# A change to a kernel

A Trainium2 kernel in Tile. Each change is traced through the code before it is run; then its result is given, and at the end why.

## The inputs

From the reference program:

~~~python
D_MODEL = 2048
BATCH = 1
SEQ = 256
DEPTH = 1
MEM_LEN = 256
D_FF = 256 * math.ceil(8 * D_MODEL / 3 / 256)
BRANCH_WIDTH = D_MODEL // 2
N_BRANCH = 3
CONV_WIDTH = BRANCH_WIDTH
CONV_K = 3
NSA_HEAD_DIM = 64
NSA_HEADS = BRANCH_WIDTH // NSA_HEAD_DIM
NSA_GROUPS = 4
NSA_HPG = NSA_HEADS // NSA_GROUPS
NSA_KV = NSA_GROUPS * NSA_HEAD_DIM
CMP_LEN = 32
CMP_STRIDE = 16
CMP_HIDDEN = 4 * NSA_HEAD_DIM
SLC_LEN = 64
SLC_TOP = 16
WIN = 512
Q_BLOCK = 128
MEM_HEADS = 4
MEM_HEAD_DIM = BRANCH_WIDTH // MEM_HEADS
EPS = 1e-6
NEG_INF = -1e30
FORCE_SCORE = 1e9
IN_SPLITS = (CONV_WIDTH, CONV_WIDTH, CONV_WIDTH,
             NSA_HEADS * NSA_HEAD_DIM,
             6 * NSA_KV,
             3 * NSA_HEADS,
             MEM_HEADS * MEM_HEAD_DIM,
             N_BRANCH * D_MODEL)
D_IN = sum(IN_SPLITS)
kernel_name = 'hybrid_conv_nsa_mem_macaron'
~~~

The reference program's inputs, by name, type and shape:

~~~text
x: float32 [1, 256, 2048]
mem: float32 [1, 256, 2048]
ffn1_norm: float32 [1, 2048]
ffn1_w_gate: float32 [1, 2048, 5632]
ffn1_w_up: float32 [1, 2048, 5632]
ffn1_w_down: float32 [1, 5632, 2048]
mix_norm: float32 [1, 2048]
mem_norm: float32 [1, 2048]
w_in: float32 [1, 2048, 12848]
conv_w: float32 [1, 3, 1024]
nsa_q_norm: float32 [1, 64]
nsa_kc_norm: float32 [1, 64]
nsa_ks_norm: float32 [1, 64]
nsa_kw_norm: float32 [1, 64]
cmp_pe_k: float32 [1, 32, 64]
cmp_w1_k: float32 [1, 2048, 256]
cmp_w2_k: float32 [1, 256, 64]
cmp_pe_v: float32 [1, 32, 64]
cmp_w1_v: float32 [1, 2048, 256]
cmp_w2_v: float32 [1, 256, 64]
w_mem_kv: float32 [1, 2048, 2048]
mem_q_norm: float32 [1, 256]
mem_k_norm: float32 [1, 256]
w_branch: float32 [1, 3, 1024, 2048]
w_o: float32 [1, 2048, 2048]
ffn2_norm: float32 [1, 2048]
ffn2_w_gate: float32 [1, 2048, 5632]
ffn2_w_up: float32 [1, 2048, 5632]
ffn2_w_down: float32 [1, 5632, 2048]
~~~

## The kernel

This version passes the check below. Parts that the changes do not touch are left out, as marked.

~~~python
from collections import deque
from contextlib import ExitStack
import numpy as np
import concourse.bass as bass
import concourse.tile as tile
# ... lines 6 to 11 stand in the diff
AX = mybir.AxisListType
P = 128
S = 256
KT = 16
D_MODEL = 2048
HID = 44
NQ = 4
HPQ = HID // NQ
CH = 8
EPS = 1e-6
# ... lines 22 to 24 left out
def order(group, late):
    out = []
    if late == "k":
        n = len(group[0])
        out = [(j, kts[i], i == 0, i == n - 1) for i in range(n) for j, kts in enumerate(group)]
    elif late:
        for j, kts in enumerate(group):
            out += [(j, k, i == 0, False) for i, k in enumerate(kts[:len(kts) - late])]
        for j, kts in enumerate(group):
            rest = kts[len(kts) - late:]
            out += [(j, k, False, i == late - 1) for i, k in enumerate(rest)]
    else:
        for j, kts in enumerate(group):
            out += [(j, k, i == 0, i == len(kts) - 1) for i, k in enumerate(kts)]
    return out
ALLK = list(range(KT))
def plan_mem():
    gs = [([("kv", f, ALLK) for f in range(4)], "k")]
    return gs + [([("kv", 2 * p, ALLK), ("kv", 2 * p + 1, ALLK)], 0) for p in range(2, 8)]
def plan_ffn():
    gs = []
    for q in range(NQ):
        for f in range(q * HPQ, (q + 1) * HPQ):
            gs.append(([("gate", f, ALLK), ("up", f, ALLK)], 2 if f == 0 else 0))
        ks = list(range(q * HPQ, (q + 1) * HPQ))
        for p in range(8):
            gs.append(([("down", 2 * p, ks), ("down", 2 * p + 1, ks)], 1 if p == 0 else 0))
    return gs
def plan_mix():
    gs = []
    for p in range(4):
        gs.append(([("qm", 2 * p, ALLK), ("qm", 2 * p + 1, ALLK)], 2 if p == 0 else 0))
    for i in range(0, 8, 2):
        gs.append(([("c", i, ALLK), ("u", i, ALLK)], 0))
        gs.append(([("c", i + 1, ALLK), ("u", i + 1, ALLK)], 0))
        gs.append(([("b", i, ALLK), ("b", i + 1, ALLK)], 0))
    for n in (0, 2, 4, None, 1, 3, 5):
        gs.append(([("ng", 0, ALLK)] if n is None else [("nkv", 2 * n, ALLK), ("nkv", 2 * n + 1, ALLK)], 0))
    for p in range(4):
        gs.append(([("nq", 2 * p, ALLK), ("nq", 2 * p + 1, ALLK)], 0))
    for br in (0, 2, 1):
        for d in range(KT):
            gs.append(([("gm%d" % br, d, ALLK), ("wb%d" % br, d, list(range(8)))], 0))
# ... lines 68 to 73 stand in the diff
NFIRST = 64
# ... lines 75 to 101 stand in the diff
        nc.scalar.activation(self.wh[:, :w], raw[:, :w], AF.Copy)
        nc.vector.tensor_tensor(self.wl[:, :w], raw[:, :w], self.wh[:, :w].bitcast(F32), op=ALU.subtract)
class Trunk:
    def __init__(self, ctx, tc, a):
        self.tc, self.nc, self.a = tc, tc.nc, a
        pool = lambda name, **k: ctx.enter_context(tc.tile_pool(name=name, **k))
        self.cp = pool("cp", bufs=1)
        self.xs = pool("xs", bufs=16)
        self.hp = pool("hp", bufs=16)
        self.wp = pool("wp", bufs=4)
        self.tp = pool("tp", bufs=2)
        self.sm = pool("sm", bufs=2)
        PS = bass.MemoryType.PSUM
        self.psw = pool("psw", bufs=2, space=PS)
        self.psa = pool("psa", bufs=1, space=PS)
        self.gains = self.cp.tile([P, NFIRST], F32, name="gains")
# ... lines 118 to 123 stand in the diff
        v = self.nc.vector
# ... lines 125 to 132 stand in the diff
        if lo >= NFIRST:
            src, lo, hi = self.par, lo - NFIRST, hi - NFIRST
        return src[:, lo:hi] if i is None else src[:, lo + i:lo + i + n]
    @property
    def ident(self):
        return self.p("ident")
    def spawn(self, gen):
        if self.step(gen):
            self.active.append(gen)
    @staticmethod
    def step(gen):
        return next(gen, StopIteration) is not StopIteration
    def tick(self):
        self.active = [g for g in self.active if self.step(g)]
        if self.queue:
            self.spawn(self.queue.popleft())
# ... lines 149 to 157 stand in the diff
            if before:
# ... lines 159 to 172 stand in the diff
        nc.vector.tensor_tensor(t[:, part], ps[:, part, :S], t[:, part], op=ALU.add)
        return t
    def split(self, src, pool=None, tag="h", scale=None):
        nc = self.nc
        h = (pool or self.hp).tile([P, 2, S], F32R, name=tag, tag=tag)
        if scale is None:
            nc.scalar.activation(h[:, 0, :], src, AF.Copy)
            nc.vector.tensor_tensor(h[:, 1, :], src, h[:, 0, :].bitcast(F32), op=ALU.subtract)
        else:
            nc.scalar.activation(h[:, 0, :], src, AF.Copy, scale=scale)
# ... lines 183 to 212 stand in the diff
            yield
            ps = self.psa.tile([P, 512], F32, name="prb", tag="pt", bufs=2)
            for tt in range(2):
                nc.tensor.transpose(ps[:, tt * P:(tt + 1) * P], r[:, tt:tt + 1].to_broadcast([P, P]), self.ident)
            nc.vector.tensor_copy(rb, ps[:, :S])
        return r, rb, side()
    def both(self, rb):
        return rb.unsqueeze(1).to_broadcast([P, 2, S])
    def head_scale(self, ps, out, r, width, post):
        nc = self.nc
        n = out.shape[2]
        rr = self.sm.tile([P, 2, 2], F32, name="rr", tag="rr")
        nc.vector.scalar_tensor_tensor(rr[:, 0, :], r, 1.0 / width, r, op0=ALU.mult, op1=ALU.mult)
        nc.vector.tensor_scalar(rr[:, 1, :], r, post, None, op0=ALU.mult)
        t = self.sm.tile([P, 2, n], F32, name="hs", tag="hs%d" % n)
# ... lines 228 to 245 stand in the diff
        ps = self.psa.tile([P, 512], F32, name="pstat", tag="pt", bufs=2)
        for tt in range(2):
            for j in range(2):
                c = 4 * tt + 2 * j
                nc.tensor.matmul(ps[:, c:c + 2], sq[:, j, tt * P:(tt + 1) * P], self.p("half"), start=True, stop=True)
        return ps[:, 0:8].rearrange("p (t o) -> p t o", t=2)
    def to_tokens(self, t, out):
        nc = self.nc
        ps = self.psa.tile([P, 512], F32, name="ptok", tag="pt", bufs=2)
        for tt in range(2):
            for j in range(2):
                c = (2 * tt + j) * P
                nc.tensor.transpose(ps[:, c:c + P], t[:, j, tt * P:(tt + 1) * P], self.ident)
        nc.scalar.activation(out, ps.rearrange("p (t j f) -> p t j f", t=2, j=2), AF.Copy)
    def ffn(self, stream, Xs, rb, xp, finish, ticks=0, tail=None):
        nc = self.nc
        plan = iter(plan_ffn())
        for q in range(NQ):
            H = {}
            for f in range(q * HPQ, (q + 1) * HPQ):
                t = self.evac(self.proj(stream, *next(plan), [Xs, Xs], ticks if f == 0 else 0))
                nc.vector.tensor_tensor(t, t, self.both(rb), op=ALU.mult)
                s = self.tp.tile([P, S], F32, name="s", tag="s", bufs=3)
                nc.scalar.activation(s, t[:, 0, :], AF.Silu)
# ... lines 270 to 292 stand in the diff
            nc.tensor.transpose(pb[:, tt * P:(tt + 1) * P], ck[:, tt, :].to_broadcast([P, P]), self.ident)
        for j in range(2):
            nc.vector.scalar_tensor_tensor(k[:, j, :], t[:, j, :], self.gg[:, 3 + j:4 + j], pb[:, :S],
                                           op0=ALU.mult, op1=ALU.mult)
    def values(self, t, rb, v):
        self.nc.vector.tensor_tensor(t, t, self.both(rb), op=ALU.mult)
        yield
# ... lines 300 to 322 stand in the diff
            if h == 2:
                for n in range(2):
                    self.spawn(self.mem_key(ts[n], n, r, km[n]))
            t = self.evac(ps)
            self.spawn(self.mem_key(t, h, r, km[h]) if h < 4 else self.values(t, rb, vm[h - 4]))
            if h < 6:
                for pr in (2 * h - 4, 2 * h - 3):
                    x = x1.tile([P, 2, S], F32, name="x1_%d" % pr)
                    nc.sync.dma_start(x, a["xT"][:, 2 * pr:2 * pr + 2, :])
                    if pr == 0:
                        self.norm_begin()
                    xp.append(x)
                    Xs += self.norm_pair(x, pr, "g1", self.xs, "xs")
            if h == 6:
                r1, rb1, side = self.norm_end()
# ... lines 338 to 346 stand in the diff
        for qt in range(2):
            for j in range(2):
                nc.tensor.matmul(ps[:, qt, :], qm[h][:, j, qt * P:(qt + 1) * P], km[h][:, j, :],
                                 start=j == 0, stop=j == 1)
# ... lines 351 to 357 stand in the diff
                                 accum_out=ssum[:, qt:qt + 1])
        f = self.sm.tile([P, 2], F32, name="f", tag="f")
        nc.vector.reciprocal(f, ssum)
        for qt in range(2):
            nc.vector.tensor_scalar(L[:, qt, :], L[:, qt, :], f[:, qt:qt + 1], None, op0=ALU.mult)
        yield
        pt = self.psa.tile([P, 2, S], F32, name="pt", tag="pt", bufs=2)
        for qt in range(2):
            for mt in range(2):
                nc.tensor.transpose(pt[:, mt, qt * P:(qt + 1) * P], L[:, qt, mt * P:(mt + 1) * P], self.ident)
        T = self.ap.tile([P, 2, S], F32, name="T", tag="T", bufs=2)
        nc.scalar.activation(T, pt, AF.Copy)
        yield
        o = self.psa.tile([P, 2, S], F32, name="o", tag="o")
        for j in range(2):
            for mt in range(2):
                nc.tensor.matmul(o[:, j, :], vm[h][:, mt, j, :], T[:, mt, :], start=mt == 0, stop=mt == 1)
        for j in range(2):
            out[2 * h + j] = self.split(o[:, j, :])
    def nsa_key(self, t, r, gain, out):
        nc = self.nc
# ... lines 379 to 385 stand in the diff
        pb = self.psa.tile([P, 512], F32, name="pckb", tag="pt", bufs=2)
        for j in range(2):
            for tt in range(2):
                nc.tensor.transpose(pb[:, j * S + tt * P:j * S + (tt + 1) * P],
                                    cw[:, tt, 2 * j:2 * j + 2, :].rearrange("p h d -> p (h d)"), self.ident)
        nc.vector.scalar_tensor_tensor(out, t, gain, pb.rearrange("p (j n) -> p j n", j=2), op0=ALU.mult, op1=ALU.mult)
# ... lines 392 to 398 stand in the diff
        yield
        pg = self.psa.tile([P, 2, S], F32, name="pg", tag="pt", bufs=2)
        for tt in range(2):
            nc.tensor.transpose(pg[:, tt, 0:P], t[:, 0, tt * P:(tt + 1) * P], self.ident)
        Gf = G.rearrange("p t h b -> p t (h b)")
        nc.scalar.activation(Gf, pg[:, :, 0:48], AF.Exp, scale=-1.0)
        nc.vector.tensor_scalar(Gf, Gf, 1.0, None, op0=ALU.add)
        nc.vector.reciprocal(Gf, Gf)
        nc.vector.tensor_tensor(G[:, :, :, 0], G[:, :, :, 0],
                                self.p("rowok").unsqueeze(2).to_broadcast([P, 2, 16]), op=ALU.mult)
    def compress(self, t, rb, kind, w1, finish):
        nc = self.nc
        nc.vector.tensor_tensor(t, t, self.both(rb), op=ALU.mult)
        E = self.ep.tile([P, 4, S], F32, name="E" + kind, tag="E")
        Ev = E.rearrange("p (a g) n -> p a g n", g=2)
        for g in range(2):
            nc.gpsimd.dma_start(Ev[0:64, :, g, :], t[64 * g:64 * g + 64, :, :])
            nc.gpsimd.dma_start(Ev[64:128, :, g, 0:S - 1], t[64 * g:64 * g + 64, :, 1:S])
        yield
        R = self.ep.tile([P, 16, 4, 15], F32, name="R" + kind, tag="R")
        E5 = E.rearrange("p g (m l o) -> p l g m o", l=8, o=2)
        for hf in range(2):
            pev = self.p("pe" + kind, 8 * hf, 8).unsqueeze(2).unsqueeze(3).to_broadcast([P, 8, 4, 15])
            nc.vector.tensor_tensor(R[:, 8 * hf:8 * hf + 8], E5[:, :, :, hf:hf + 15, 0], pev, op=ALU.add)
        ps = self.psa.tile([P, 2, S], F32, name="phid", tag="o")
        for f in range(2):
            w = self.ep.tile([P, KT, P], F32, name="w1", tag="w1")
            nc.sync.dma_start(w, w1[:, f])
            yield
            for k in ALLK:
                nc.tensor.matmul(ps[:, f, :60], w[:, k, :], R[:, k].rearrange("p g n -> p (g n)"),
                                 start=k == 0, stop=k == 15)
        hid = self.ap.tile([P, 2, 60], F32, name="hid", tag="hid", bufs=1)
        e = self.ap.tile([P, 2, 60], F32, name="hexp", tag="hexp", bufs=1)
        nc.scalar.activation(e, ps[:, :, :60], AF.Exp, scale=-1.0)
        nc.vector.tensor_scalar(e, e, 1.0, None, op0=ALU.add)
        nc.vector.reciprocal(e, e)
        nc.vector.tensor_tensor(hid, ps[:, :, :60], e, op=ALU.mult)
        yield
        yield from finish(hid.rearrange("p f (g n) -> p f g n", g=4))
    def comp_keys(self, hid, out):
        nc = self.nc
        ps = self.psa.tile([P, 512], F32, name="pkc", tag="pt", bufs=2)
        hv = hid.rearrange("p f (a g) n -> p f a g n", g=2)
        for g in range(2):
            for f in range(2):
# ... lines 445 to 459 stand in the diff
        ps = self.psa.tile([P, 4, 64], F32, name="pvc", tag="pt", bufs=2)
        for i in range(4):
            for g in range(4):
                for f in range(2):
                    nc.tensor.matmul(ps[32 * i:32 * i + 15, g, :], hid[:, f, g, :], self.p("w2v", 64 * f, 64),
                                     start=f == 0, stop=f == 1, tile_position=(0, 32 * i))
        for i in range(4):
            nc.vector.tensor_copy(out[32 * i:32 * i + 15, i], ps[32 * i:32 * i + 15])
        return
        yield
    def comp_attention(self, a, g, Q, CQ, kc, G, Pp, ptc):
        nc = self.nc
        ps = self.psa.tile([P, 512], F32, name="scc", tag="sc")
        pv = ps[:, :120].rearrange("p (t i n) -> p t i n", t=2, i=4)
        sl = slice(64 * g, 64 * g + 64)
        for i in range(4):
            for tt in range(2):
                nc.tensor.matmul(pv[:, tt, i, :], Q[2 * a + i // 2][sl, i % 2, tt * P:(tt + 1) * P], kc[sl, a, :],
                                 start=True, stop=True)
        shp = [P, 2, 4, 15]
        L = self.ap.tile(shp, F32, name="Lc", tag="Lc", bufs=2)
        nc.vector.tensor_tensor(L, pv, CQ[a][:, :, :, g].unsqueeze(3).to_broadcast(shp), op=ALU.mult)
        cm = self.p("cmask").rearrange("p (t n) -> p t n", t=2).unsqueeze(2).to_broadcast(shp)
        nc.vector.tensor_tensor(L, L, cm, op=ALU.min)
        m = self.sm.tile([P, 2, 4], F32, name="mc", tag="mc")
        nc.vector.tensor_reduce(m, L, axis=AX.X, op=ALU.max)
        nc.vector.tensor_tensor(L, L, m.unsqueeze(3).to_broadcast(shp), op=ALU.subtract)
        nc.scalar.activation(L, L, AF.Exp)
        s = self.sm.tile([P, 2, 4], F32, name="scm", tag="scm")
        nc.vector.tensor_reduce(s, L, axis=AX.X, op=ALU.add)
        nc.vector.reciprocal(s, s)
        h0 = 8 * a + 4 * g
        nc.vector.tensor_tensor(s, s, G[:, :, h0:h0 + 4, 0], op=ALU.mult)
        nc.vector.tensor_tensor(Pp[:, :, :, 0:15], L, s.unsqueeze(3).to_broadcast(shp), op=ALU.mult)
        yield
        pt = self.psa.tile([P, 512], F32, name="ptc", tag="pt", bufs=2)
        for tt in range(2):
            nc.tensor.transpose(pt[:, tt * P:(tt + 1) * P], Pp[:, tt].rearrange("p i n -> p (i n)"), self.ident)
        ptc[a, g] = self.yp.tile([P, S], F32, name="ptc%d%d" % (a, g), tag="ptc%d" % g)
        nc.vector.tensor_copy(ptc[a, g], pt[:, :S])
    def causal_unit(self, j, g, br, Q, CQ, k, v, G, begin, end):
        nc = self.nc
        a, i, jj = j // 4, j % 4, j % 2
        q, c = Q[j // 2], CQ[a]
        head = 8 * a + 4 * g + i
        sl = slice(64 * g, 64 * g + 64)
# ... lines 506 to 512 stand in the diff
        for qt, mk in ((0, self.p("mask", P, P)), (1, self.p("mask"))):
            nc.vector.scalar_tensor_tensor(L[:, cols[qt]], ps[:, cols[qt]], c[:, qt, i, g:g + 1], mk,
                                           op0=ALU.mult, op1=ALU.min)
        for qt in range(2):
            nc.vector.tensor_reduce(nm[:, qt:qt + 1], L[:, cols[qt]], axis=AX.X, op=ALU.max, negate=True)
        for qt in range(2):
            nc.scalar.activation(L[:, cols[qt]], L[:, cols[qt]], AF.Exp, bias=nm[:, qt:qt + 1],
# ... lines 520 to 522 left out
        nc.vector.tensor_tensor(f, f, G[:, :, head, br], op=ALU.mult)
        for qt in range(2):
            nc.vector.tensor_scalar(L[:, cols[qt]], L[:, cols[qt]], f[:, qt:qt + 1], None, op0=ALU.mult)
        yield
        pt = self.psa.tile([P, 512], F32, name="pt", tag="pt", bufs=2)
        for n in range(3):
            nc.tensor.transpose(pt[:, n * P:(n + 1) * P], L[:, n * P:(n + 1) * P], self.ident)
        T = self.ap.tile([P, 512], F32, name="T", tag="T", bufs=2)
        nc.scalar.activation(T[:, :3 * P], pt[:, :3 * P], AF.Copy)
        yield
# ... lines 533 to 536 left out
    def nsa_pair(self, j, Q, cq, kv, vcz, ptc, G, out):
        nc = self.nc
        state = {"o": None, "n": 0}
        def begin():
            if state["o"] is None:
                o = state["o"] = self.psa.tile([P, 512], F32, name="on", tag="o")
                for g in range(2):
                    nc.tensor.matmul(o[64 * g:64 * g + 64, 0:S], vcz[:, j % 4, 2 * (j // 4) + g, :], ptc[j // 4, g],
# ... lines 545 to 553 left out
    def run(self):
        nc, tc, a = self.nc, self.tc, self.a
        kvs = ExitStack()
        kvp = kvs.enter_context(tc.tile_pool(name="kvp", bufs=1))
        with tc.tile_pool(name="x1", bufs=1, side="right") as x1:
            km, vm, xp, Xs, rb = self.mem_kv(kvp, x1)
# ... lines 560 to 566 left out
            self.drain()
        Xs = Xn
        r, rb, side = self.norm_end()
        self.spawn(side)
        st = Stream(self, a["w_mix"], plan_mix())
        plan = iter(plan_mix())
# ... lines 573 to 584 left out
        self.queue.extend(self.mem_head(h, qm, cq, km, vm, Ym) for h in range(4))
        Yc = []
        for i0 in range(0, 8, 2):
            zs = []
            for i in (i0, i0 + 1):
                t = self.evac(self.proj(st, *next(plan), [Xs, Xs], 1))
                nc.vector.tensor_tensor(t, t, self.both(rb), op=ALU.mult)
                nc.vector.tensor_tensor(t[:, 0, :], t[:, 0, :], t[:, 1, :], op=ALU.mult)
                y = self.tp.tile([P, S], F32, name="yc", tag="s", bufs=3)
                w = lambda k: self.p("conv", 3 * i + k)
                nc.vector.tensor_scalar(y, t[:, 0, :], w(2), None, op0=ALU.mult)
                for k in (1, 0):
                    n = S - (2 - k)
                    nc.vector.scalar_tensor_tensor(y[:, 2 - k:], t[:, 0, :n], w(k), y[:, 2 - k:],
                                                   op0=ALU.mult, op1=ALU.add)
                zs.append(y)
            t = self.evac(self.proj(st, *next(plan), [Xs, Xs], 1))
            nc.vector.tensor_tensor(t, t, self.both(rb), op=ALU.mult)
            for j in range(2):
                nc.vector.tensor_tensor(zs[j], zs[j], t[:, j, :], op=ALU.mult)
                Yc.append(self.split(zs[j]))
        self.drain()
# ... lines 607 to 609 left out
        np_ = self.yp = npool.enter_context(tc.tile_pool(name="np", bufs=1))
        group = lambda ticks=2: self.evac(self.proj(st, *next(plan), [Xs, Xs], ticks))
        with tc.tile_pool(name="ep", bufs=1, side="right") as self.ep:
            vcz = np_.tile([P, 4, 4, 64], F32, name="vcz")
            nc.gpsimd.memset(vcz, 0.0)
# ... lines 615 to 620 left out
            kw = np_.tile([P, 2, S], F32, name="kw")
            vs = np_.tile([P, 2, 2, P], F32, name="vs")
            vw = np_.tile([P, 2, 2, P], F32, name="vw")
            self.spawn(self.compress(group(), rb, "k", a["w1k"], lambda hid: self.comp_keys(hid, kc)))
            self.spawn(self.nsa_key(group(), r, self.gg[:, 1:2], ks))
# ... lines 626 to 634 stand in the diff
            def queries():
                p = len(Q)
                q = np_.tile([P, 2, S], F32, name="nq%d" % p)
                self.evac(self.proj(st, *next(plan), [Xs, Xs], 2), t=q)
                if p % 2 == 0:
                    CQ.append(np_.tile([P, 2, 4, 2], F32, name="cq%d" % p))
                c = CQ[-1][:, :, 2 * (p % 2):2 * (p % 2) + 2, :].rearrange("p t i g -> p t (i g)")
                self.spawn(self.nsa_query(q, r, c))
# ... lines 643 to 653 stand in the diff
            for j in range(4 * ga, 4 * ga + 4):
                self.nsa_pair(j, Q, CQ, kv, vcz, ptc, G, Yn)
        queries()
        queries()
        merged = [mgp.tile([P, S], F32, name="mg%d" % d) for d in range(KT)]
        Mg = []
        for bi, Y in enumerate((Yc, Ym, Yn)):
            if bi == 2:
                self.drain()
            for d in range(KT):
                ticks = 0 if bi == 2 else 2 if d % 4 == 3 else 1
                t = self.evac(self.proj(st, *next(plan), [Xs, Y], ticks))
                nc.vector.tensor_tensor(t[:, 0, :], t[:, 0, :], rb, op=ALU.mult)
                s = self.tp.tile([P, S], F32, name="th", tag="s", bufs=3)
                nc.scalar.activation(s, t[:, 0, :], AF.Tanh, scale=0.5)
                dst = merged[d] if bi == 0 else s
                nc.vector.scalar_tensor_tensor(dst, s, 1.0, t[:, 1, :], op0=ALU.add, op1=ALU.mult)
                if bi:
                    nc.vector.tensor_tensor(merged[d], merged[d], s, op=ALU.add)
                if bi == 2:
                    Mg.append(self.split(merged[d], scale=0.5))
        mg.__exit__(None, None, None)
        npool.close()
        aps.close()
        with tc.tile_pool(name="x2", bufs=1, side="right") as x2p:
            Xs, xp = [], []
# ... lines 680 to 686 stand in the diff
                xp.append(x)
                Xs += self.norm_pair(x, pr, "g2", self.xs, "xs")
            r, rb, side = self.norm_end()
            self.spawn(side)
            def store(pr, x, part):
                nc.sync.dma_start(a["out"][:, 2 * pr + part.start:2 * pr + part.stop, :], x[:, part])
            self.ffn(Stream(self, a["w_ffn2"], plan_ffn()), Xs, rb, xp, store, ticks=4, tail=True)
# ... lines 694 to 710 stand in the diff
    sh = m.shape
    m = m.reshape(sh[:axis] + (2, 2, 4, 64) + sh[axis + 1:])
    return np.swapaxes(m, axis + 1, axis + 2).reshape(sh)
def _arrays(i):
    z = {k: np.asarray(v)[0] for k, v in i.items()}
    feat = lambda m: np.ascontiguousarray(m.T.reshape(KT, P, S).transpose(1, 0, 2))
# ... lines 717 to 725 left out
    hidden = lambda m: np.ascontiguousarray(m.reshape(KT, P, 2, P).transpose(1, 2, 0, 3))
    par = np.zeros((P, NPAR), np.float32)
    def put(name, m):
        lo, hi = PAR[name]
        par[:, lo:hi] = m.reshape(P, hi - lo)
    for name, src in (("g1", "ffn1_norm"), ("gmix", "mix_norm"), ("gmem", "mem_norm"), ("g2", "ffn2_norm")):
        put(name, z[src].reshape(KT, P).T)
    put("conv", z["conv_w"].reshape(3, 8, P).transpose(2, 1, 0))
    for name, src in (("nq", "nsa_q_norm"), ("nkc", "nsa_kc_norm"), ("nks", "nsa_ks_norm"), ("nkw", "nsa_kw_norm")):
        put(name, np.concatenate([z[src], z[src]]))
    put("pek", z["cmp_pe_k"].reshape(16, P).T)
    put("pev", z["cmp_pe_v"].reshape(16, P).T)
    put("mq", z["mem_q_norm"].reshape(2, P).T)
    put("mk", z["mem_k_norm"].reshape(2, P).T)
    put("w2k", z["cmp_w2_k"].reshape(2, P, 64).transpose(1, 0, 2))
    put("w2v", z["cmp_w2_v"].reshape(2, P, 64).transpose(1, 0, 2))
    q = np.arange(P)
    put("ident", np.eye(P, dtype=np.float32))
# ... lines 744 to 755 stand in the diff
            "w_ffn2": _pack(ffn(2), plan_ffn())}
def build(nc, shapes):
    a = {k: nc.dram_tensor(k, s, F32, kind="ExternalInput").ap() for k, s in shapes.items()}
    a["out"] = nc.dram_tensor("out_0_dram", (P, KT, S), F32, kind="ExternalOutput").ap()
    a["xspill"] = nc.dram_tensor("xspill", (P, KT, S), F32, kind="Internal").ap()
    with tile.TileContext(nc) as tc:
        kernel_body(tc, a)
def kernel(**inputs):
    import concourse.bacc as _bacc
    from concourse.bass_utils import run_bass_kernel_spmd as _run
# ... lines 766 to 770 left out
    return np.ascontiguousarray(got.transpose(2, 1, 0).reshape(1, S, D_MODEL))
~~~

## The check

Each version is built for the chip and then run in the instruction-level simulator with its race detector on. The run must end, and the outputs must be finite and agree with the reference within bounds. A version can fail by a data race, a semaphore race, a deadlock, NaN or inf, wrong values, a read of memory that it has not written, or a refusal by the build. The simulator fills memory that was never written with NaN and refuses most reads of bytes that still belong to an earlier tile. Tile gives a tile its slot at its first write; tiles of one tag take their slots in the order in which the code first writes them, while other ready work may be reordered; a deadlock over slots is found when the kernel is built.

## Change 1, to the kernel above

~~~diff
--- before.py
+++ after.py
@@ -6,6 +6,7 @@
 from concourse import mybir
 from concourse._compat import with_exitstack
 F32 = mybir.dt.float32
+BF16 = mybir.dt.bfloat16
 F32R = mybir.dt.float32r
 AF = mybir.ActivationFunctionType
 ALU = mybir.AluOpType
@@ -68,6 +69,13 @@
     for p in range(8):
         gs.append(([("wo", 2 * p, ALLK), ("wo", 2 * p + 1, ALLK)], 2 if p == 0 else 0))
     return gs
+def cuts(n, ramp=()):
+    out, at = [], 0
+    for w in ramp:
+        out.append((at, w))
+        at += w
+    return out + [(i, min(CH, n - i)) for i in range(at, n, CH)]
+RAMP = (2, 2, 4)
 def tiles_of(plan):
     return [(g[j][0], g[j][1], k) for g, late in plan for j, k, _, _ in order([m[2] for m in g], late)]
 PAR = {}
@@ -75,27 +83,29 @@
 _n = 0
 for _name, _w in (("g1", 16), ("gmix", 16), ("gmem", 16), ("g2", 16), ("conv", 24), ("nq", 1), ("nkc", 1), ("nks", 1),
                   ("nkw", 1), ("pek", 16), ("pev", 16), ("mq", 2), ("mk", 2), ("w2k", 128), ("w2v", 128),
-                  ("ident", 128), ("mask", 256), ("ones", 2), ("half", 2), ("block", 128), ("cmask", 30), ("rowok", 2)):
+                  ("ident", 128), ("mask", 256), ("ones", 2), ("half", 2), ("cmask", 30), ("rowok", 2)):
     PAR[_name] = (_n, _n + _w)
     _n += _w
 NPAR = _n
 class Stream:
-    def __init__(self, K, ap, plan):
+    def __init__(self, K, ap, plan, ramp=()):
         self.K, self.ap, self.want, self.i = K, ap, tiles_of(plan), 0
+        self.cuts = deque(cuts(len(self.want), ramp))
+        self.at, self.n = 0, 0
     def next(self, what):
         assert self.want[self.i] == what, (self.want[self.i], what)
-        c, o = divmod(self.i, CH)
-        if o == 0:
-            self.fetch(c)
+        if self.i == self.at + self.n:
+            self.fetch()
+        o = self.i - self.at
         self.i += 1
         s = slice(o * P, (o + 1) * P)
         return self.wh[:, s], self.wl[:, s]
-    def fetch(self, c):
+    def fetch(self):
         K, nc = self.K, self.K.nc
-        n = min(CH, len(self.want) - c * CH)
-        w = n * P
+        self.at, self.n = self.cuts.popleft()
+        w = self.n * P
         raw = K.wp.tile([P, CH * P], F32, name="wraw", tag="wraw", bufs=4)
-        src = bass.AP(tensor=self.ap.tensor, offset=self.ap.offset + c * CH * P * P, ap=[[w, P], [1, w]])
+        src = bass.AP(tensor=self.ap.tensor, offset=self.ap.offset + self.at * P * P, ap=[[w, P], [1, w]])
         nc.sync.dma_start(raw[:, :w], src)
         self.wh = K.wp.tile([P, CH * P], F32R, name="whi", tag="whi", bufs=4)
         self.wl = K.wp.tile([P, CH * P], F32R, name="wlo", tag="wlo", bufs=4)
@@ -118,6 +128,14 @@
         self.nc.sync.dma_start(self.gains, a["par"][:, :NFIRST])
         self.par = self.cp.tile([P, NPAR - NFIRST], F32, name="par")
         self.active, self.queue = [], deque()
+        self.mhalf = self.cp.tile([P, 32], F32, name="mhalf")
+        self.nc.vector.memset(self.mhalf[:, :16], -0.5)
+        self.nc.scalar.activation(self.mhalf[:, 16:], self.mhalf[:, :16], AF.Copy)
+        z = self.tp.tile([P, 2, 512], BF16, name="zero", tag="t", bufs=3)
+        self.nc.vector.memset(z, 0.0)
+        w = self.psa.tile([P, 512], F32, name="warm", tag="pt", bufs=2)
+        for _ in range(9):
+            self.nc.tensor.matmul(w, z[:, 0, :P], z[:, 1, :], start=True, stop=True)
     def consts(self):
         self.nc.sync.dma_start(self.par, self.a["par"][:, NFIRST:])
         self.gg = self.cp.tile([P, 5], F32, name="gg")
@@ -125,8 +143,6 @@
         for n, (x, y) in enumerate((("nkc", "nq"), ("nks", "nq"), ("nkw", "nq"))):
             v.tensor_tensor(self.gg[:, n:n + 1], self.p(x), self.p(y), op=ALU.mult)
         v.tensor_tensor(self.gg[:, 3:5], self.p("mk"), self.p("mq"), op=ALU.mult)
-        self.mhalf = self.cp.tile([P, 32], F32, name="mhalf")
-        v.memset(self.mhalf, -0.5)
     def p(self, name, i=None, n=1):
         lo, hi = PAR[name]
         src = self.gains
@@ -149,9 +165,11 @@
     def drain(self):
         while self.active or self.queue:
             self.tick()
-    def proj(self, stream, group, late, X, ticks=0, before=None):
-        nc = self.nc
-        pss = [self.psw.tile([P, 2, 512], F32, name="psw", tag="psw") for _ in range((len(group) + 1) // 2)]
+    def proj(self, stream, group, late, X, ticks=0, before=None, fold=False):
+        nc = self.nc
+        pw = self.psw.tile([P, 2, 512], F32, name="psw", tag="psw")
+        pss = [pw[:, 0, :], pw[:, 1, :]]
+        pss += [self.psa.tile([P, 512], F32, name="pso", tag=tag) for tag in ("sc", "o")[:len(group) - 2]]
         seq = order([m[2] for m in group], late)
         at = [len(seq) * (n + 1) // ticks - 1 for n in range(ticks)]
         for n, (j, k, first, last) in enumerate(seq):
@@ -159,14 +177,19 @@
                 before(j, k)
             wh, wl = stream.next((group[j][0], group[j][1], k))
             x = X[j][k]
-            ps = pss[j // 2]
-            nc.tensor.matmul(ps[:, j % 2, :], wh, x.rearrange("p a n -> p (a n)"), start=first, stop=False)
-            nc.tensor.matmul(ps[:, j % 2, :S], wl, x[:, 0, :], start=False, stop=last)
+            ps = pss[j]
+            if fold:
+                for n2 in range(2):
+                    nc.tensor.matmul(ps[:, :S], wh, x[:, n2, :], start=first and n2 == 0, stop=False)
+            else:
+                nc.tensor.matmul(ps, wh, x.rearrange("p a n -> p (a n)"), start=first, stop=False)
+            nc.tensor.matmul(ps[:, :S], wl, x[:, 0, :], start=False, stop=last)
             if n in at:
                 self.tick()
-        return pss if len(pss) > 1 else pss[0]
+        return [pw] + pss[2:]
     def evac(self, ps, t=None, part=slice(0, 2)):
         nc = self.nc
+        ps = ps[0]
         if t is None:
             t = self.tp.tile([P, 2, S], F32, name="t", tag="t", bufs=3)
         nc.scalar.activation(t[:, part], ps[:, part, S:], AF.Copy)
@@ -183,30 +206,33 @@
             nc.vector.scalar_tensor_tensor(h[:, 1, :], src, scale, h[:, 0, :].bitcast(F32), op0=ALU.mult, op1=ALU.subtract)
         return h
     def norm_begin(self):
-        self.acc, self.accn = None, 0
-    def norm_pair(self, x, pr, gain, pool, tag):
-        nc = self.nc
-        sq = self.tp.tile([P, 2, S], F32, name="sq", tag="sq")
-        nc.scalar.activation(sq, x, AF.Square)
-        if self.accn == 0:
+        self.acc = None
+    def norm_parts(self, x, pr, gain, pool, tag):
+        return [self.split(x[:, j, :], pool, tag, scale=self.p(gain, 2 * pr + j)) for j in range(2)]
+    def norm_sum(self, x):
+        nc = self.nc
+        sq = self.squares(x)
+        if self.acc is None:
             self.acc = self.tp.tile([P, 2, S], F32, name="acc", tag="acc", bufs=1)
             nc.vector.tensor_copy(self.acc, sq)
         else:
             nc.vector.tensor_tensor(self.acc, self.acc, sq, op=ALU.add)
-        self.accn += 1
-        return [self.split(x[:, j, :], pool, tag, scale=self.p(gain, 2 * pr + j)) for j in range(2)]
+    def norm_pair(self, x, pr, gain, pool, tag):
+        parts = self.norm_parts(x, pr, gain, pool, tag)
+        self.norm_sum(x)
+        return parts
     def norm_end(self):
         nc = self.nc
         r = self.sm.tile([P, 2], F32, name="rtok", tag="rtok")
         rb = self.tp.tile([P, S], F32, name="rb", tag="rb")
         acc = self.acc
         def side():
+            nc.vector.tensor_tensor(acc[:, 0, :], acc[:, 0, :], acc[:, 1, :], op=ALU.add)
             yield
             ps = self.psa.tile([P, 512], F32, name="pstat", tag="pt", bufs=2)
             for tt in range(2):
-                for j in range(2):
-                    nc.tensor.matmul(ps[:, 2 * tt:2 * tt + 2], acc[:, j, tt * P:(tt + 1) * P], self.p("ones"),
-                                     start=j == 0, stop=j == 1)
+                nc.tensor.matmul(ps[:, 2 * tt:2 * tt + 2], acc[:, 0, tt * P:(tt + 1) * P], self.p("ones"),
+                                 start=True, stop=True)
             nc.vector.tensor_scalar(r, ps[:, 0:4].rearrange("p (t o) -> p t o", o=2)[:, :, 0], 1.0 / D_MODEL, EPS,
                                     op0=ALU.mult, op1=ALU.add)
             nc.gpsimd.tensor_tensor(r, r, self.mhalf[:, :2], op=ALU.pow)
@@ -228,18 +254,20 @@
         nc.vector.tensor_tensor(t, ps, rr[:, 0, :].unsqueeze(2).to_broadcast([P, 2, n]), op=ALU.mult)
         nc.vector.tensor_scalar(t, t, EPS, None, op0=ALU.add)
         nc.gpsimd.tensor_tensor(t, t, self.mhalf[:, :2 * n].rearrange("p (a b) -> p a b", a=2), op=ALU.pow)
+        yield
         nc.vector.tensor_tensor(out, t, rr[:, 1, :].unsqueeze(2).to_broadcast([P, 2, n]), op=ALU.mult)
-    def squares(self, t):
+    def squares(self, t, fold=False):
         sq = self.tp.tile([P, 2, S], F32, name="sq", tag="sq")
         self.nc.scalar.activation(sq, t, AF.Square)
+        if fold:
+            self.nc.vector.tensor_tensor(sq[:, 0, :], sq[:, 0, :], sq[:, 1, :], op=ALU.add)
         return sq
     def wide_stats(self, sq):
         nc = self.nc
         ps = self.psa.tile([P, 512], F32, name="pstat", tag="pt", bufs=2)
         for tt in range(2):
-            for j in range(2):
-                nc.tensor.matmul(ps[:, 2 * tt:2 * tt + 2], sq[:, j, tt * P:(tt + 1) * P], self.p("ones"),
-                                 start=j == 0, stop=j == 1)
+            nc.tensor.matmul(ps[:, 2 * tt:2 * tt + 2], sq[:, 0, tt * P:(tt + 1) * P], self.p("ones"),
+                             start=True, stop=True)
         return ps[:, 0:4].rearrange("p (t o) -> p t o", o=2)[:, :, 0:1]
     def half_stats(self, sq):
         nc = self.nc
@@ -270,23 +298,20 @@
                 nc.vector.tensor_tensor(s, s, t[:, 1, :], op=ALU.mult)
                 H[f] = self.split(s)
             for pr in range(8):
-                ps = self.proj(stream, *next(plan), [H, H])
-                parts = [slice(0, 2)]
-                t = None
-                if tail and q == NQ - 1 and pr == 7:
-                    parts = [slice(0, 1), slice(1, 2)]
-                for part in parts:
-                    t = self.evac(ps, t, part)
+                last = tail and q == NQ - 1 and pr == 7
+                ps = self.proj(stream, *next(plan), [H, H], fold=last)
+                for part in [slice(0, 1), slice(1, 2)] if last else [slice(0, 2)]:
+                    t = ps[0][:, :, :S] if last else self.evac(ps)
                     nc.vector.scalar_tensor_tensor(xp[pr][:, part], t[:, part], 0.5, xp[pr][:, part],
                                                    op0=ALU.mult, op1=ALU.add)
                     if q == NQ - 1:
                         finish(pr, xp[pr], part)
     def mem_key(self, t, h, r, k):
         nc = self.nc
-        sq = self.squares(t)
+        sq = self.squares(t, True)
         yield
         ck = self.sm.tile([P, 2, 1], F32, name="ck", tag="ckm")
-        self.head_scale(self.wide_stats(sq), ck, r, 256.0, 1.0)
+        yield from self.head_scale(self.wide_stats(sq), ck, r, 256.0, 1.0)
         yield
         pb = self.psa.tile([P, 512], F32, name="pckb", tag="pt", bufs=2)
         for tt in range(2):
@@ -300,23 +325,31 @@
         self.to_tokens(t, v)
     def mem_kv(self, kvp, x1):
         nc, a = self.nc, self.a
-        M = {}
+        M, xs = {}, []
         self.norm_begin()
         def load(j, k):
             if k not in M:
-                x = self.tp.tile([P, 2, S], F32, name="xin", tag="xin", bufs=2)
+                x = self.tp.tile([P, 2, S], F32, name="xin", tag="xin", bufs=3)
                 nc.sync.dma_start(x, a["memT"][:, k:k + 2, :])
-                M[k], M[k + 1] = self.norm_pair(x, k // 2, "gmem", self.hp, "h")
-                if k == 2:
+                M[k], M[k + 1] = self.norm_parts(x, k // 2, "gmem", self.hp, "h")
+                xs.append(x)
+                if k == 6:
                     self.consts()
-        st = Stream(self, a["w_mem"], plan_mem())
+                if k >= 4:
+                    self.norm_sum(xs.pop(0))
+        st = Stream(self, a["w_mem"], plan_mem(), RAMP)
         plan = iter(plan_mem())
         pss = self.proj(st, *next(plan), [M] * 4, before=load)
+        for x in xs:
+            self.norm_sum(x)
         r, rb, side = self.norm_end()
         self.spawn(side)
         km = [kvp.tile([P, 2, S], F32, name="km%d" % h) for h in range(4)]
         vm = [kvp.tile([P, 2, 2, P], F32, name="vm%d" % h) for h in range(4)]
-        ts = [self.evac(ps) for ps in pss]
+        ts = [self.evac(pss), self.tp.tile([P, 2, S], F32, name="t", tag="t", bufs=3)]
+        for j in range(2):
+            nc.scalar.activation(ts[1][:, j, :], pss[1 + j][:, S:], AF.Copy)
+            nc.vector.tensor_tensor(ts[1][:, j, :], pss[1 + j][:, :S], ts[1][:, j, :], op=ALU.add)
         xp, Xs = [], []
         for h in range(2, 8):
             ps = self.proj(st, *next(plan), [M, M], 3)
@@ -338,9 +371,9 @@
                 self.spawn(side)
         return km, vm, xp, Xs, rb1
     def mem_query(self, q, r, c):
-        sq = self.squares(q)
-        yield
-        self.head_scale(self.wide_stats(sq), c, r, 256.0, 1.0 / 16)
+        sq = self.squares(q, True)
+        yield
+        yield from self.head_scale(self.wide_stats(sq), c, r, 256.0, 1.0 / 16)
     def mem_head(self, h, qm, cq, km, vm, out):
         nc = self.nc
         ps = self.psa.tile([P, 2, S], F32, name="sc", tag="sc")
@@ -351,7 +384,7 @@
         nb = self.sm.tile([P, 2], F32, name="nb", tag="nb")
         nc.vector.tensor_reduce(nb, ps, axis=AX.X, op=ALU.max, negate=True)
         nc.vector.tensor_tensor(nb, nb, cq[h][:, :, 0], op=ALU.mult)
-        L = self.ap.tile([P, 2, S], F32, name="Lm", tag="L", bufs=3)
+        L = self.ap.tile([P, 2, S], F32, name="Lm", tag="L", bufs=2)
         ssum = self.sm.tile([P, 2], F32, name="ssum", tag="ssum")
         for qt in range(2):
             nc.scalar.activation(L[:, qt, :], ps[:, qt, :], AF.Exp, bias=nb[:, qt:qt + 1], scale=cq[h][:, qt, :],
@@ -379,7 +412,7 @@
         sq = self.squares(t)
         yield
         c = self.sm.tile([P, 2, 4], F32, name="ckn", tag="ckn")
-        self.head_scale(self.half_stats(sq), c, r, 64.0, 1.0)
+        yield from self.head_scale(self.half_stats(sq), c, r, 64.0, 1.0)
         cw = self.tp.tile([P, 2, 4, 64], F32, name="cw", tag="sq")
         nc.vector.tensor_copy(cw, c.unsqueeze(3).to_broadcast([P, 2, 4, 64]))
         yield
@@ -392,7 +425,7 @@
     def nsa_query(self, q, r, c):
         sq = self.squares(q)
         yield
-        self.head_scale(self.half_stats(sq), c, r, 64.0, 1.0 / 8)
+        yield from self.head_scale(self.half_stats(sq), c, r, 64.0, 1.0 / 8)
     def nsa_gates(self, t, rb, G):
         nc = self.nc
         nc.vector.tensor_tensor(t[:, 0, :], t[:, 0, :], rb, op=ALU.mult)
@@ -445,15 +478,22 @@
                 nc.tensor.matmul(ps[64 * g:64 * g + 64, 0:30].rearrange("p (a n) -> p a n", a=2),
                                  self.p("w2k", 64 * f, 64), hv[:, f, :, g, :], start=f == 0, stop=f == 1)
         sq = self.ap.tile([P, 30], F32, name="ksq", tag="ksq", bufs=1)
+        c = self.ap.tile([30, 2], F32, name="kcs", tag="kcs", bufs=1)
+        cw = self.ap.tile([30, 2, 64], F32, name="kcw", tag="kcw", bufs=1)
         kr = self.ap.tile([P, 30], F32, name="kr", tag="kr", bufs=1)
         nc.scalar.activation(sq, ps[:, 0:30], AF.Square)
         nc.vector.tensor_copy(kr, ps[:, 0:30])
         yield
         p2 = self.psa.tile([P, 512], F32, name="pks", tag="pt", bufs=2)
-        nc.tensor.matmul(p2[:, 0:30], self.p("block"), sq, start=True, stop=True)
-        nc.vector.tensor_scalar(sq, p2[:, 0:30], 1.0 / 64, EPS, op0=ALU.mult, op1=ALU.add)
-        nc.gpsimd.tensor_tensor(sq, sq, self.mhalf[:, :30], op=ALU.pow)
-        nc.vector.scalar_tensor_tensor(out.rearrange("p a n -> p (a n)"), kr, self.gg[:, 0:1], sq,
+        nc.tensor.matmul(p2[:30, 0:2], sq, self.p("half"), start=True, stop=True)
+        nc.vector.tensor_scalar(c, p2[:30, 0:2], 1.0 / 64, EPS, op0=ALU.mult, op1=ALU.add)
+        nc.gpsimd.tensor_tensor(c, c, self.mhalf[:30, :2], op=ALU.pow)
+        yield
+        nc.vector.tensor_copy(cw, c.unsqueeze(2).to_broadcast([30, 2, 64]))
+        yield
+        p3 = self.psa.tile([P, 512], F32, name="pkw", tag="pt", bufs=2)
+        nc.tensor.transpose(p3[:, :30], cw.rearrange("p g d -> p (g d)"), self.p("ident")[:30, :30])
+        nc.vector.scalar_tensor_tensor(out.rearrange("p a n -> p (a n)"), kr, self.gg[:, 0:1], p3[:, :30],
                                        op0=ALU.mult, op1=ALU.mult)
     def comp_values(self, hid, out):
         nc = self.nc
@@ -506,7 +546,7 @@
         ps = self.psa.tile([P, 512], F32, name="sc", tag="sc")
         nc.tensor.matmul(ps[:, 0:P], q[sl, jj, 0:P], k[sl, a, 0:P], start=True, stop=True)
         nc.tensor.matmul(ps[:, P:3 * P], q[sl, jj, P:S], k[sl, a, :], start=True, stop=True)
-        L = self.ap.tile([P, 512], F32, name="L", tag="L", bufs=3)
+        L = self.ap.tile([P, 512], F32, name="L", tag="L", bufs=2)
         nm = self.sm.tile([P, 2], F32, name="nb", tag="nb")
         ssum = self.sm.tile([P, 2], F32, name="ssum", tag="ssum")
         cols = (slice(0, P), slice(P, 3 * P))
@@ -626,9 +666,8 @@
             self.spawn(self.nsa_key(group(), r, self.gg[:, 2:3], kw))
             t = self.evac(self.proj(st, *next(plan), [Xs], 2), part=slice(0, 1))
             self.spawn(self.nsa_gates(t, rb, G))
-            t = group()
-            self.drain()
-            self.spawn(self.compress(t, rb, "v", a["w1v"], lambda hid: self.comp_values(hid, vcz)))
+            cv = self.compress(group(), rb, "v", a["w1v"], lambda hid: self.comp_values(hid, vcz))
+            self.spawn(cv)
             self.spawn(self.values(group(), rb, vs))
             self.spawn(self.values(group(), rb, vw))
             Q, CQ = [], []
@@ -643,11 +682,13 @@
                 Q.append(q)
             queries()
             queries()
-            self.drain()
+            for _ in cv:
+                pass
         mg = tc.tile_pool(name="mg", bufs=1, side="right")
         mgp = mg.__enter__()
         ptc, Yn = {}, {}
         kv = ((1, ks, vs), (2, kw, vw))
+        self.queue.extend([iter(()), iter(())])
         for ga in range(2):
             for g in range(2):
                 self.queue.append(self.comp_attention(ga, g, Q, CQ, kc, G, pps[g], ptc))
@@ -680,7 +721,7 @@
             self.norm_begin()
             for pr in range(8):
                 x = x2p.tile([P, 2, S], F32, name="x2_%d" % pr)
-                xi = self.tp.tile([P, 2, S], F32, name="xin", tag="xin", bufs=2)
+                xi = self.tp.tile([P, 2, S], F32, name="xin", tag="xin", bufs=3)
                 nc.sync.dma_start(xi, a["xspill"][:, 2 * pr:2 * pr + 2, :])
                 t = self.evac(self.proj(st, *next(plan), [Mg, Mg]))
                 nc.vector.tensor_tensor(x, t, xi, op=ALU.add)
@@ -694,17 +735,16 @@
 @with_exitstack
 def kernel_body(ctx: ExitStack, tc: tile.TileContext, a):
     Trunk(ctx, tc, a).run()
-def _pack(mats, plan):
+def _pack(mats, plan, ramp=()):
     want = tiles_of(plan)
     four = {}
     for key, m in mats.items():
         k, f = m.shape
         four[key] = m.reshape(k // P, P, f // P, P)
     out = np.empty(len(want) * P * P, np.float32)
-    for c in range(0, len(want), CH):
-        n = min(CH, len(want) - c)
-        dst = out[c * P * P:(c + n) * P * P].reshape(P, n, P)
-        for i, (key, f, k) in enumerate(want[c:c + n]):
+    for at, n in cuts(len(want), ramp):
+        dst = out[at * P * P:(at + n) * P * P].reshape(P, n, P)
+        for i, (key, f, k) in enumerate(want[at:at + n]):
             dst[:, i, :] = four[key][k, :, f, :]
     return out
 def _heads(m, axis):
@@ -744,12 +784,11 @@
     put("mask", np.concatenate([np.full((P, P), BIG), np.where(q[None, :] <= q[:, None], BIG, NEG)], axis=1))
     put("ones", np.ones((P, 2)))
     put("half", (q[:, None] // 64 == np.arange(2)[None, :]) * 1.0)
-    put("block", (q[:, None] // 64 == q[None, :] // 64) * 1.0)
     tok = q[:, None] + P * np.arange(2)[None, :]
     put("cmask", np.where(16 * np.arange(15) + 31 <= tok[:, :, None], BIG, NEG))
     put("rowok", (tok >= 31) * 1.0)
     return {"xT": feat(z["x"]), "memT": feat(z["mem"]), "par": par,
-            "w_mem": _pack({"kv": z["w_mem_kv"]}, plan_mem()),
+            "w_mem": _pack({"kv": z["w_mem_kv"]}, plan_mem(), RAMP),
             "w_ffn1": _pack(ffn(1), plan_ffn()),
             "w_mix": _pack(mix, plan_mix()),
             "w1k": hidden(z["cmp_w1_k"]), "w1v": hidden(z["cmp_w1_v"]),
~~~

### Trace

1. The hunks in order.
- BF16 name. `cuts` and `RAMP` added; "block" leaves `par`.
- `Stream` fetches by `cuts`.
- `mhalf` moves to `__init__`; a bf16 tile in tag "t" and nine matmuls into tag "pt" are added.
- `proj` uses one psw tile plus "sc" and "o" for members 3 and 4, has `fold`, returns a list; `evac` takes `ps[0]`.
- Norm: `norm_parts`, `norm_sum`; `side` adds the halves of acc.
- `head_scale` yields; `squares` can fold; `wide_stats` reads half 0 only.
- ffn tail reads PSUM directly. `mem_kv`: xin bufs 3, delayed sums, new `ts`.
- Tag "L" goes from 3 to 2 bufs. `comp_keys` gets kcs, kcw, a transpose.
- Two drains go; two `iter(())` enter the queue. `_pack` follows `cuts`.

2. Does the fetch match the packing? `cuts(256, RAMP)` gives (0,2), (2,2), (4,4), (8,8), ..., (248,8). In `next`, i=0 equals 0+0, so (0,2) is fetched; i=2 fetches (2,2), i=4 fetches (4,4), i=8 fetches (8,8), i=255 has o=7. The offset is `self.at * P * P` with row pitch w=n*128, and `_pack` reshapes the same range to (P, n, P). `w_mem` has RAMP on both sides; the other streams have none. They match.

3. Start-up. z is [128,2,512] bf16, 2048 bytes, the size of the fp32 tile in tag "t". The memset covers it before the matmuls; output is [128,512] fp32, one bank, each with start=True. Nothing reads it. `mhalf[:, :16]` is memset and columns 16..31 are copied from it, so the later reads (2 or 8 columns, or 30 rows by 2) meet written bytes.

4. `proj` banks. psw has 2 bufs of 2 banks, psa has pt 2, sc 1, o 1: eight. Group of 4: `("sc","o")[:2]`, both whole-bank tiles with their own start. Group of 2: `[:0]`, nothing. Group of 1 ("ng"): the slice is `[:-1]`, giving one "sc" tile. Does it hold a slot? It is never written, and a slot comes only at first write. The list starts with pw, and `evac` with part 0:1 reads only its first bank. `pss[1]` and `pss[2]` are the two extra tiles, so `ts[1]` gets both halves.

5. xin slots. k=0, 2, 4 take three slots; at k=4 `norm_sum(xs.pop(0))` reads x0 after x2 is split. k=6 reuses x0's slot; k=14 is the sixth pop, and the loop after `proj` sums the last two. `gmem` is in columns 32..47 of `gains`, so `consts` at k=6 is early enough. `side` runs its acc addition at spawn and its matmul at the first tick of h=2, before the next acc is made.

6. `head_scale` becomes a generator. All four callers use `yield from`. At h=2 three `mem_key` generators start with no tick between them. On h=3's first tick each writes rr and hs (2 bufs), and the outputs come at tick 2. Is there a slot cycle? rr3 and hs3 wait for output 1; output 1 needs pow 1 and ck1, neither depending on the third key. sq3 waits for pstat1's matmuls, which need sq1 only. pstat3 waits for hs1. ck3 waits for pckb1, which waits for pt order and hs2. No chain comes back to the write that it starts from, so each resolves. The keys end at h=3's third tick, before the next "t" tile.

7. Folded stats. `mem_key` and `mem_query` call `squares(..., True)`, so half 0 holds the sum. The nsa callers leave it unfolded and `half_stats` reads both j. In `side`, acc half 0 likewise holds the sum.

8. ffn tail. For pr=7, q=3, each k does wh·x0 with start only at n2=0, then wh·x1, then wl·x0, all in `[:, :S]`. That is the same sum as the two-half form. The vector op has one PSUM input; xp is in SBUF.

9. `mem_query` now needs two ticks. The heads are queued after the four queries. The last query finishes on the second tick after its spawn, `mem_head(3)` starts on the fourth. For `mem_head(0)`, ticks during the qm projections matter; those lines are left out, so nothing is concluded from them.

10. `comp_keys`. p2[:30,0:2] = sq.T @ half, [30,2]; pow reads `mhalf[:30,:2]`, in SBUF on GpSimd. cw [30,2,64] is flattened to [30,128], transposed with a 30×30 identity to [128,30]: row 64g+d holds c[m,g], as the block matrix gave. kr is written earlier. The final vector op takes one PSUM tensor input, consistent with the Trainium skill's PSUM page limiting a VectorE instruction to one tensor input from PSUM.

11. Drain before compress v. Compress k runs at spawn and then needs seven ticks: R, f=0, f=1 with hid, then the four steps of `comp_keys`. Groups ks, kw, ng and v give eight ticks before cv is spawned, so k has ended. "t" tiles: gates reuses k's slot (read at spawn); v reuses ks's (ended at tick 3 after its spawn); vs reuses kw's (ended in v's group); vw reuses gates'. cv needs four ticks and has them by the end of vw's group; `for _ in cv` would finish it otherwise, and a finished generator in `active` is simply dropped. ep closes with no user left, before mg opens.

12. Second drain. nsa_query(1) is pending with two steps. `queries()` for p=2 gives two ticks, each stepping `active` first and popping an empty iterator; both steps are done. The third tick starts `comp_attention(0, 0)`, so CQ[0] is complete. kc, G, vs, vw and vcz are written by then. For ga=1, queries 2 and 3 precede, with the pairs of ga=0 queued between.

13. L with 2 bufs: a unit writes L in its first step and transposes it in the next, and one unit is popped per tick, after `active` is stepped. Two slots suffice. Space in the mix phase: xin +2048, L −2048, block −512, kcw +512, kcs 8 bytes; growth is tiny.

14. Weighing: no fault is met. The riskiest access is the read of CQ[0] by `comp_attention` with the drain gone; `self.queue.extend([iter(()), iter(())])` closes it. The residue is the unprinted tick count before `mem_head(0)`. The forecast is a pass.

Verdict before the run: it passes the check (chance of passing: 86 in 100).

### Result

The version passed the check.

## Why change 1 passed

A near version read memory that it had not written, or went out of bounds:

~~~text
RuntimeError: Attempt to read data for sbuf tensor cq0_10425 (id: 1599) accessed memory that's potentially conflicting with
  - qm0_7721 (line 619, id: 1198)
~~~

From that version to this one:

~~~diff
--- before.py
+++ after.py
@@ -689,4 +689,5 @@
         ptc, Yn = {}, {}
         kv = ((1, ks, vs), (2, kw, vw))
+        self.queue.extend([iter(()), iter(())])
         for ga in range(2):
             for g in range(2):
~~~

Removing `self.drain()` after the first two `queries()` was the riskiest edit. `nsa_query(1)` then still has two steps left: its statistics, and the last line of `head_scale`, which writes half of `CQ[0]`. `comp_attention` reads all four entries of `CQ[a][:, :, :, g]` in its first step.

`tick` steps `self.active` first and pops one queue entry afterwards. The third `queries()` gives two ticks. With `self.queue.extend([iter(()), iter(())])` they pop only empty iterators, which `spawn` drops at once. The second tick's active step writes the missing half, and `comp_attention(0, 0)` starts on the third tick, inside the fourth `queries()`.

The near version lacks only that line. Its first tick runs `nsa_query(1)` up to the new `yield` in `head_scale`, then pops `comp_attention(0, 0)`, whose read comes before the write in the code. The message names a read of `cq0_10425` over bytes that still belong to `qm0_7721`. That the unwritten columns are those of query 1 is likely, since the message names no columns; query 0 had its two ticks.

By the count, one empty iterator would already do, because the active step precedes the pop; not run. The rule on such reads comes from the statement of the check and from the message; the tick order comes from the code.

On a chip. No chip run of this version is shown, and a pass in the simulator leaves that open.

The trace in hindsight. The forecast was right. Step 12 decided it, counting two pending steps against two ticks before `comp_attention(0, 0)`; step 14 named the same read and line. Recounted: seven ticks needed and eight given for compress k, four and four for `cv`, six pops of eight `xin` tiles, eight PSUM banks, 256 `w_mem` tiles.

Step 9 left `mem_head(0)` open, as the qm loop is not printed. Step 12 on `ga=1` rests partly on unprinted queueing in `nsa_pair`, and step 13 on partly unprinted lines of `causal_unit`. The pass settles these doubts, and the slot-cycle question of step 6, for the build and simulator only.

To carry over. When a drain between a generator that writes a tile and a queued one that reads it is removed, or a `yield` is added before the write, count the writer's remaining steps against the ticks before the reader is popped, noting whether active work is stepped first.
